# A change to a kernel

A Trainium2 kernel in Tile. Each change is traced through the code before it is run; then its result is given, and at the end why.

## The inputs

From the reference program:

~~~python
D_MODEL = 2048
BATCH = 1
SEQ = 256
DEPTH = 2
GRID_W = 64
CTX_LEN = 256
HD = 64
H_A = 8
D_A = H_A * HD
H_B = 12
HKV_B = 4
D_B = H_B * HD
KV_B = HKV_B * HD
H_C = 6
NOPE_C = 128
ROPE_DIM = 64
QK_C = NOPE_C + ROPE_DIM
V_C = 128
D_C = H_C * V_C
Q_LORA = 768
KV_LORA = 512
D_MIX = D_A + D_B + D_C
N_IN = 3 * D_A + D_B + 2 * KV_B + Q_LORA + KV_LORA + ROPE_DIM + D_MIX
NA_ROWS = 8
NA_COLS = 16
SW_WINDOW = 128
SW_BLOCK = 128
Q_BLOCK = 128
ROPE_BASE = 10000.0
ADA_SCALE = 0.5
EPS = 1e-6
NEG_INF = -1e30
DEPTH_2 = 1
MEM_LEN = 256
SG_CHUNK = 128
SG_GROUPS = 8
SG_WIDTH = D_MODEL // 2
SG_GROUP_DIM = SG_WIDTH // SG_GROUPS
GLA_HEADS = 4
GLA_DK = D_MODEL // 2
GLA_DV = D_MODEL
GLA_HEAD_K = GLA_DK // GLA_HEADS
GLA_HEAD_V = GLA_DV // GLA_HEADS
GLA_GATE_RANK = 16
GLA_TAU = 16.0
GLA_CHUNK = 64
GLA_LOG_DECAY_MIN = -1.0
XA_HEADS = 4
XA_HEAD_DIM = 128
XA_WIDTH = XA_HEADS * XA_HEAD_DIM
D_FF = 5632
CONV_WIDTH = 3
_drawn_inputs = setup_inputs
def setup_inputs(seed=0):
    out = dict(first_inputs(seed))
    for name, value in second_inputs(seed + 1).items():
        if name != "x":
            out[name + "_2"] = value
    return out
def setup_inputs(seed=0):
    import zlib
    import numpy as np
    out = dict(_drawn_inputs(seed))
    spreads = {}
    factors = {'norm_w': 8.0,
     'b_ada': 8.0,
     'qn_a': 8.0,
     'kn_a': 8.0,
     'rpb_a': 8.0,
     'qn_b': 8.0,
     'kn_b': 8.0,
     'sink_b': 8.0,
     'qa_norm': 8.0,
     'kva_norm': 8.0,
     'w_qb': 2.855,
     'qn_c': 8.0,
     'kn_c': 8.0,
     'sg_ln_b_2': 64.0,
     'ffn_conv_b_2': 31.608,
     'pre_norm_mix_2': 7.51,
     'sg_ln_g_2': 8.0,
     'sg_b_2': 8.0,
     'gla_w_gate2_2': 8.0,
     'gla_b_gate_2': 24.45,
     'gla_norm_g_2': 8.0,
     'post_norm_mix_2': 8.0,
     'pre_norm_xa_2': 8.0,
     'mem_norm_g_2': 8.0,
     'post_norm_xa_2': 8.0,
     'pre_norm_ffn_2': 8.0,
     'post_norm_ffn_2': 8.0}
    for name, (base, spread) in spreads.items():
        noise = np.random.default_rng([zlib.crc32(name.encode()), seed]).standard_normal(out[name].shape)
        drawn = base * np.exp(spread * noise) if base else spread * noise
        out[name] = __import__('jax').numpy.asarray(drawn.astype(out[name].dtype))
    for name, factor in factors.items():
        out[name] = (out[name] * factor).astype(out[name].dtype)
    return out
~~~

## The kernel

This version passes the check below. Parts that the changes do not touch are left out, as marked.

~~~python
import math
from contextlib import ExitStack
import numpy as np
import concourse.bass as bass
import concourse.tile as tile
from concourse import mybir
from concourse._compat import with_exitstack
from concourse.masks import make_identity
F32 = mybir.dt.float32
F32R = mybir.dt.float32r
AF = mybir.ActivationFunctionType
OP = mybir.AluOpType
# ... lines 13 to 16 left out
D = 2048
NKT = D // 128
# ... lines 19 to 44 left out
def _cs(name, n):
    CS[name] = (sum(v[1] for v in CS.values()), n)
# ... lines 47 to 49 left out
NCS = sum(v[1] for v in CS.values())
def constants():
    out = np.zeros((128, NCS), np.float32)
    p = np.arange(128)
    def put(name, v):
        a, n = CS[name]
        out[:, a:a + n] = v
    put("flip", (p[:, None] // 64 == p[None] // 64) & (p[:, None] % 64 == 63 - p[None] % 64))
    qc, kc = 63 - p % 64, np.arange(64)
    st = np.clip(qc - 8, 0, 48)
    put("amask", np.where((kc[None] >= st[:, None]) & (kc[None] < st[:, None] + 16), 0.0, NEG))
    put("bm0", np.where(p[None] <= p[:, None], 0.0, NEG))
    put("bm1", np.where(p[None] >= p[:, None], 0.0, NEG))
# ... lines 63 to 66 left out
    ang = np.concatenate([ar, ar, ac, ac], -1).astype(np.float32)
    sgn = np.repeat(np.float32([-1, 1, -1, 1]), 16)
    put("cos", np.cos(ang).astype(np.float32).reshape(2, 128, 64).transpose(1, 0, 2).reshape(128, 128))
    put("sin", (np.sin(ang).astype(np.float32) * sgn).reshape(2, 128, 64).transpose(1, 0, 2).reshape(128, 128))
    same = p[:, None] // 64 == p[None] // 64
    put("tri", same & (p[:, None] <= p[None]))
    put("stri", same & (p[:, None] > p[None]))
    return out
_Z = [[(4160 + 512 * j, 512)] for j in range(4)]
_N512 = lambda n, first=0: [[(first + 512 * j, 512)] for j in range(n)]
CHUNKS = {
# ... lines 78 to 85 stand in the diff
    "xa_wq_2": (D, _N512(1)), "xa_wk_2": (D, _N512(1)), "xa_wv_2": (D, _N512(1)), "xa_wo_2": (512, _N512(4)),
    "ffn_w_up_2": (D, [[(256 * b, 256), (DFF + 256 * b, 256)] for b in range(22)]),
    "ffn_w_down_2": (DFF, _N512(4)),
}
for _l in range(2):
    CHUNKS[f"w_qb{_l}"] = (768, [[(384 * j, 384)] for j in range(3)])
    CHUNKS[f"w_kvb{_l}"] = (512, _N512(3))
    CHUNKS[f"w_out{_l}"] = (D, _N512(4))
PARTS = [(0, 2), (2, 2), (4, 4), (8, 4), (12, 4)]
def packed(name, w):
    rows, chunks = CHUNKS[name]
    out = []
    for ch in chunks:
        x = np.concatenate([w[:, c:c + n] for c, n in ch], axis=1)
        out.append(x.reshape(rows // 256, 2, 128, -1).transpose(0, 2, 1, 3).ravel())
    return np.concatenate(out)
def packed_ada(w):
    x = w[0].reshape(16, 128, 3, D)
    out = [x[:, :, :2, 128 * k0:128 * (k0 + n)].ravel() for k0, n in PARTS]
    for l, n in [(0, n) for n in range(8, 12)] + [(1, n) for n in range(12)]:
        out.append(w[l][:, 512 * n:512 * n + 512].ravel())
    return np.concatenate(out)
class Weights:
    def __init__(self, ap, name):
        self.ap, self.at, o = ap, {}, 0
        rows, chunks = CHUNKS[name]
        for ch in chunks:
            self.at[tuple(ch)] = o
            o += rows * sum(n for _, n in ch)
    def block(self, k0, pieces):
        n = sum(m for _, m in pieces)
        return n, bass.AP(tensor=self.ap.tensor, offset=self.ap.offset + self.at[tuple(pieces)] + k0 * 128 * n,
# ... lines 118 to 120 left out
        self.T, self.n, self.make, self.per, self.units = T, n, make, 512 // T, []
# ... lines 122 to 139 left out
class K:
    rate = urate = 1.0
    lag, lag2 = (wait,), ()
    def __init__(self, ctx, tc, a):
# ... lines 144 to 148 left out
        self.const = ctx.enter_context(tc.tile_pool(name="const", bufs=1))
        self.str = ctx.enter_context(tc.tile_pool(name="stream", bufs=3))
        self.up = ctx.enter_context(tc.tile_pool(name="units", bufs=1))
        self.sm = ctx.enter_context(tc.tile_pool(name="small", bufs=8))
        self.ps = ctx.enter_context(tc.tile_pool(name="psum", bufs=1, space=bass.MemoryType.PSUM))
# ... lines 154 to 158 left out
        self.ident = self.const.tile([128, 128], F32, name="ident")
# ... lines 160 to 164 left out
    def v(self, name, i=0, n=1):
        a = VT[name][0] + i
        return self.vt[:, a:a + n]
# ... lines 168 to 173 left out
    def U(self, name, dt=F32):
        return self.up.tile([128, 512], dt, name=self.name(name), tag="U", bufs=UNITS)
# ... lines 176 to 179 left out
    def psum(self, tag, name="p"):
        return self.ps.tile([128, 512], F32, name=self.name(f"{name}{tag}"), tag=tag,
                            bufs={"d": 4, "s": 2, "t": 1, "o": 1}[tag])
    def small(self, n=16):
        return self.sm.tile([128, 16], F32, name=self.name("sm"), tag="s", bufs=40)[:, :n]
    def push(self, *stages):
        self.jobs.append((self.asked, list(stages)))
    def urge(self, first, then=()):
        new = [*first, *([wait] * HOLD if then else []), *then]
        self.urgent += new
        self.asked += len(new)
# ... lines 191 to 221 left out
    def rstd(self, ss, n, count):
        nc = self.nc
        ms, r = self.small(n), self.small(n)
# ... lines 225 to 227 left out
    def copy(self, out, in_, scale=None):
        nc = self.nc
        self.alt = (self.alt + 1) % 3
        if self.alt:
            if scale is None:
                nc.scalar.activation(out, in_, AF.Copy)
            elif isinstance(scale, float):
                nc.scalar.activation(out, in_, AF.Copy, scale=scale)
            else:
                nc.scalar.activation(out, in_, AF.Identity, scale=scale)
        elif scale is None:
            nc.vector.tensor_copy(out, in_)
        else:
            nc.vector.tensor_scalar(out, in_, scale, None, op0=OP.mult)
    def split(self, hi, lo, src):
        self.nc.scalar.activation(hi, src, AF.Copy)
        self.nc.vector.tensor_sub(lo, src, hi.bitcast(F32))
    def halves(self, src, new=None):
        hi, lo = (new or self.U)("hi", dt=F32R), (new or self.U)("lo", dt=F32R)
        n = src.shape[-1]
        self.split(hi[:, :n], lo[:, :n], src)
        return hi, lo
    def w(self, name):
        return Weights(self.a[name], name)
    def weights(self, w, k0, pieces):
        nc = self.nc
        raw = self.str.tile([128, 2, 512], F32, name=self.name("raw"), tag="raw", bufs=3)
        n, src = w.block(k0, pieces)
        nc.sync.dma_start(raw[:, :, :n], src)
        out = []
        for j in range(2):
            hi = self.str.tile([128, 512], F32R, name=self.name("hi"), tag="hi", bufs=4)
            lo = self.str.tile([128, 512], F32R, name=self.name("lo"), tag="lo", bufs=4)
# ... lines 261 to 267 stand in the diff
        for i in range(0, len(kts), 2):
            ks = kts[i:i + 2]
            wt = self.weights(w, ks[0], pieces)
            for (hi, lo), kt in zip(wt, ks):
# ... lines 272 to 283 stand in the diff
        nt = sum(p[1] for p in pieces) // 128
        banks = [self.psum("d", what) for _ in range(-(-nt // per))]
        for k0 in range(0, nk, 2):
            for j, (hi, lo) in enumerate(self.weights(w, k0, pieces)):
                kt = k0 + j
                xh, xl = act.part(kt, 0), act.part(kt, 1)
                for c in range(nt):
                    s = slice(c * 128, c * 128 + 128)
                    p = banks[c // per][:, c % per * T:c % per * T + T]
                    nc.tensor.matmul(p, lhsT=hi[:, s], rhs=xh, start=kt == 0 and c % per == 0, stop=False,
                                     skip_group_check=True)
                    nc.tensor.matmul(p, lhsT=hi[:, s], rhs=xl, start=False, stop=False, skip_group_check=True)
                    nc.tensor.matmul(p, lhsT=lo[:, s], rhs=xh, start=False, stop=kt == nk - 1, skip_group_check=True)
                self.tick()
        evac(banks)
    def sumsq(self, tiles):
        nc = self.nc
        ss, out = self.small(len(tiles)), self.small(1)
        for i, t in enumerate(tiles):
            scr = self.temp("scr")
            nc.scalar.activation(scr[:, :t.shape[-1]], t, AF.Square, accum_out=ss[:, i:i + 1])
# ... lines 305 to 308 left out
    def unit(self, T, ks, src, gain=None, rb=None, shift=None, new=None):
        nc = self.nc
        n = len(ks) * T
        pt = self.psum("s", "tr")
        for j, kt in enumerate(ks):
            for t in range(T // 128):
                o = j * T + t * 128
                nc.tensor.transpose(pt[:, o:o + 128], src(kt, t), self.ident)
# ... lines 317 to 330 left out
    def rows(self, r, out):
        nc = self.nc
        n = 128 * len(r)
        pt = self.psum("t", "rb")
# ... lines 335 to 339 left out
    def normT(self, X, gain, shift=None, ss=None, now=False):
        T = 128 * len(X)
# ... lines 342 to 354 left out
    def scores(self, qk, nk, bias=None, mask=None, sink=None):
# ... lines 356 to 370 left out
        P = self.temp("P", tag="P", bufs=3)
# ... lines 372 to 378 left out
    def turn(self, P, nk, PT, q):
        pt = self.psum("t", "pT")
# ... lines 381 to 387 left out
    def values(self, parts, nk):
        nc = self.nc
        po = self.psum("o", "o")
# ... lines 391 to 397 left out
class Block1(K):
# ... lines 399 to 408 left out
    def finish_ada(self, l, k0, n):
        nc = self.nc
        t = self.adaT[l]
        for s in range(2):
            sh, sc = t[:, 0, s, k0:k0 + n], t[:, 1, s, k0:k0 + n]
# ... lines 414 to 416 left out
    def ada_pe(self, k0, n, cst, done):
# ... lines 418 to 420 left out
        st = {}
# ... lines 422 to 438 left out
        def end():
            sb = self.temp("ada")
            nc.scalar.activation(sb[:, :W], st[0][:, :W], AF.Copy)
            pt = self.psum("t", "ada")
# ... lines 443 to 452 left out
    def ada_steps(self, l, n, streams):
        nc = self.nc
        w = self.a["w_ada"]
        st = {}
# ... lines 457 to 472 left out
        def end():
            pt = self.psum("t", "ad")
# ... lines 475 to 478 left out
            k0, ns = n % 4 * 4, len(streams)
# ... lines 480 to 487 left out
    def gate(self, l, s, n):
        nc = self.nc
        t = self.adaT[l]
        pt = self.psum("t", "gate")
# ... lines 492 to 498 left out
    def rope_tables(self, l):
# ... lines 500 to 507 left out
        for i, n in enumerate(("qb", "kb", "qc", "kc")):
# ... lines 509 to 515 left out
            for t in range(2):
                for h in range(2):
                    nc.gpsimd.tensor_tensor(So[:, t, :, h], sv[:, t, :, h], gv[:, :, 1 - h], op=OP.mult)
# ... lines 519 to 524 left out
        nc.vector.tensor_scalar(self.nsink, self.sink, -1.0, None, op0=OP.mult)
    def rope(self, out, x, which, t):
        nc = self.nc
        C, S = self.rt[which]
        H = x.shape[1]
        tmp = self.temp("rt")[:, :H * 64]
        hs = x.ap[1][0]
        sw = bass.AP(tensor=x.tensor, offset=x.offset + 16, ap=[list(x.ap[0]), [hs, H], [32, 2], [-16, 2], [1, 16]])
        nc.vector.tensor_tensor(tmp.rearrange("p (n b h d) -> p n b h d", n=H, b=2, h=2), sw,
                                S[:, t].rearrange("p (b h d) -> p b h d", b=2, h=2)[:, None].to_broadcast(
                                    [128, H, 2, 2, 16]), op=OP.mult)
        nc.vector.tensor_tensor(out, x, C[:, None, t].to_broadcast([128, H, 64]), op=OP.mult)
        nc.gpsimd.tensor_tensor(out, out, tmp.rearrange("p (n d) -> p n d", n=H), op=OP.add)
    def head_rstd(self, x, dim, extra=None):
        nc = self.nc
        H, d = x.shape[1], x.shape[2]
        sv = self.temp("sq")[:, :H * d].rearrange("p (n d) -> p n d", n=H)
        nc.scalar.activation(sv, x, AF.Square)
        ss = self.small(H)
        nc.vector.tensor_reduce(ss, sv, op=OP.add, axis=AX.X)
        if extra is not None:
            nc.vector.tensor_scalar(ss, ss, extra, None, op0=OP.add)
# ... lines 547 to 552 stand in the diff
        per = 512 // W
        def go(i0):
            u = self.U("T")
            pt = self.psum("s", "toT")
            for i in range(i0, min(i0 + per, len(rows))):
                b = (i - i0) * W
                for t in cols:
                    nc.tensor.transpose(pt[:, b + t * 128:b + t * 128 + 128], rows[i](t), self.ident)
                for s in range(2):
                    if 2 * s in cols:
                        a = slice(b + s * 256, b + s * 256 + 256)
                        self.copy(u[:, a], pt[:, a], scales[i](s))
                put(i, u[:, b:b + W])
        return [lambda i0=i0: go(i0) for i0 in range(0, len(rows), per)]
    def layer(self, l, h, hl, hcols, qcols, x_get, x_put):
        nc, a = self.nc, self.a
        both = hcols == qcols
        w_in = self.w(f"w_in{l}")
        KTS = list(range(NKT))
# ... lines 572 to 587 stand in the diff
            self.copy(V["va", t], ps)
        def vb_part(t, ps):
            if ("vb", t // 2) not in V:
                V["vb", t // 2] = self.U("vb")
            self.copy(V["vb", t // 2][:, t % 2 * 256:t % 2 * 256 + 256], ps)
        def cq_part(o):
            def f(t, ps):
                x = self.B("cqx", bufs=4, cols=256) if o == 0 else self.N("cq")
                self.copy(x[:, :ps.shape[-1]], ps)
                N.setdefault(("cq", t), []).append(x[:, :ps.shape[-1]])
            return f
        def ckv_part(o):
            def f(t, ps):
                n = min(512 - o, ps.shape[-1])
                if ("ckv", t) not in N:
                    N["ckv", t] = [self.N("ckv")]
                self.copy(N["ckv", t][0][:, o:o + n], ps[:, :n])
                if n < ps.shape[-1]:
                    N["kpe", t] = self.B("kpe", bufs=4, cols=64)
                    self.copy(N["kpe", t], ps[:, n:])
            return f
        def multi(*fs):
            def f(t, ps):
                o = 0
                for n, g in fs:
# ... lines 613 to 665 stand in the diff
            n = sum(x.shape[-1] for x in N[seg, cols[0]])
            def norm(t):
                xs = N.pop((seg, t))
                r = self.rstd(self.sumsq(xs), 1, n)
                for x in xs:
                    nc.vector.tensor_scalar(x, x, r, None, op0=OP.mult)
                src[t] = [x[:, k:k + 128] for x in xs for k in range(0, x.shape[-1], 128)]
            self.urge([lambda t=t: norm(t) for t in cols])
            Tl = 128 * len(cols)
            pl = 512 // Tl
            lora[seg] = Act(Tl, n // 128, lambda u: self.unit(
                Tl, [u * pl + i for i in range(pl)], lambda kt, t: src[cols[t]][kt],
                lambda kt, s: self.v(f"{gname}{l}", kt)))
        def proc_kpe():
            def go(t):
                x = N.pop(("kpe", t))
                kss[t] = self.B("kss", bufs=4, cols=1)
                nc.scalar.activation(self.temp("sq")[:, :64], x, AF.Square, accum_out=kss[t])
                kpr[t] = self.B("kpr", bufs=4, cols=64)
                if t < 2:
                    self.rope(kpr[t][:, None, :], x[:, None, :], "kc", t)
                else:
                    nc.vector.tensor_tensor(kpr[t], x, self.kcg, op=OP.mult)
            self.urge([lambda t=t: go(t) for t in hcols])
        def keys(s):
            return (0, 512, (0, 1, 2, 3)) if s == 0 else (256, 256, (2, 3))
        def job_ab(g, m, s):
            k0, nk, kts = keys(s)
            PTs, P = {}, {}
            def first(hd, q):
# ... lines 696 to 702 stand in the diff
                        rp = a["rp"]
                        for r in range(2):
                            base = ((l * 8 + hd) * 15 + 7 - (2 * t + r)) * 128
                            nc.gpsimd.dma_start(Hv[64 * r:64 * r + 64], bass.AP(
                                tensor=rp.tensor, offset=rp.offset + base, ap=[[1, 64], [128, 4], [1, 64]]))
                        nc.gpsimd.tensor_tensor(Hv, Hv, self.c("amask")[:, None, :].to_broadcast([128, 4, 64]),
# ... lines 709 to 721 stand in the diff
                self.turn(P.pop((hd, q)), nk, PTs[hd], q)
            def val(hd, kt):
                if g == "a":
                    return V["va", kt][:, hd * 64:hd * 64 + 64]
                o = kt % 2 * 256 + hd // 3 * 64
                return V["vb", kt // 2][:, o:o + 64]
            def end():
                po = self.values([(64 * i, PTs[2 * m + i], [val(2 * m + i, kt) for kt in kts]) for i in range(2)], nk)
                ct = m if g == "a" else 4 + m
                self.copy(Y(ct)[:, 256 * s:256 * s + 256], po)
                ready.add((ct, s))
            for hd in (2 * m, 2 * m + 1):
                for q in range(2):
                    st = [lambda hd=hd, q=q: first(hd, q), *self.lag, lambda hd=hd, q=q: second(hd, q)]
                    self.push(*st, *([*self.lag2, end] if hd % 2 and q else []))
        def job_c(hd, s):
            k0, nk, kts = keys(s)
            j, po = hd // 2, hd % 2 * 64
            st, P = {}, {}
            def first(q):
                tt = slice((2 * s + q) * 128, (2 * s + q) * 128 + 128)
                ks = slice(k0, k0 + nk)
                P[q] = self.scores([(Q["c", hd][:, tt], KK["c", hd][:, ks]),
                                    (Q["cr", j][po:po + 64, tt], KK["cr", j][po:po + 64, ks])], nk)
            def second(q):
                if q == 0:
                    st[0] = self.PT(nk)
                self.turn(P.pop(q), nk, st[0], q)
            def end():
                vs = [V[kt // 2, j][:, kt % 2 * 256 + hd % 2 * 128:kt % 2 * 256 + hd % 2 * 128 + 128] for kt in kts]
                p = self.values([(0, st[0], vs)], nk)
                ct = 10 + hd
                o = ct % per * T + 256 * s
                nc.vector.tensor_mul(Y(ct)[:, 256 * s:256 * s + 256], p, Zu[ct // per][:, o:o + 256])
                ready.add((ct, s))
            self.push(lambda: first(0), *self.lag, lambda: second(0))
            self.push(lambda: first(1), *self.lag, lambda: second(1), *self.lag2, end)
        def z_chunk(ct0):
            def evac(banks):
                for i, p in enumerate(banks):
                    u = ct0 // per + i
                    if u * per >= 10:
                        Zu[u] = self.U("Z")
                        nc.scalar.activation(Zu[u], p, AF.Silu)
                        continue
                    assert all((u * per + k, s) in ready for k in range(per) for s in streams)
                    x = self.temp("sz")
# ... lines 769 to 796 stand in the diff
            lora_norm("cq", qcols, "qa_norm")
            dn([(3584, 288)], hcols, ckv_part(0), "ckv")
            dn([(3872, 288)], hcols, ckv_part(288), "ckv")
            lora_norm("ckv", hcols, "kva_norm")
            proc_kpe()
            z_chunk(12)
# ... lines 803 to 825 stand in the diff
            z_chunk(8)
        qsc = 192.0 ** -0.5
        wq, wk = self.w(f"w_qb{l}"), self.w(f"w_kvb{l}")
        def c_put(kind, j):
            def put(i, x):
                (Q if kind == "q" else KK)[("c", 2 * j + i) if i < 2 else ("cr", j)] = x
            return put
        def c_q(j):
            self.dense(lora["cq"], list(range(6)), wq, [(384 * j, 384)], qcols, to_nat("qc"), what=f"L{l}qc")
            src = {}
            xs = {t: N.pop(("qc", t)) for t in qcols}
            def norm(t):
                x = src[t] = xs[t]
                xv = x[:, :384].rearrange("p (n d) -> p n d", n=2)
                r = self.head_rstd(xv, 192)
                o = x[:, 384:512].rearrange("p (n d) -> p n d", n=2)
                y = self.temp("rq")[:, :128].rearrange("p (n d) -> p n d", n=2) if t < 2 else o
                for b, e, z in ((0, 128, xv[:, :, 0:128]), (128, 192, y)):
                    nc.vector.tensor_tensor(z, xv[:, :, b:e], r[:, :, None].to_broadcast([128, 2, e - b]), op=OP.mult)
                if t < 2:
                    self.rope(o, y, "qc", t)
            gn, gr = self.gains[l, "qcn"], self.gains[l, "qcr"]
            self.urge([lambda t=t: norm(t) for t in qcols],
                      self.toT([lambda t: src[t][:, 0:128], lambda t: src[t][:, 192:320], lambda t: src[t][:, 384:512]],
                               qcols, [lambda s: gn, lambda s: gn, lambda s: gr if s else qsc], c_put("q", j)))
        def c_k(j):
            def evac(t, ps):
                x = N["kc", t] = self.N("kc")
                pv = ps.rearrange("p (n d) -> p n d", n=2)
                self.copy(x[:, :256].rearrange("p (n d) -> p n d", n=2), pv[:, :, 0:128])
                if (t // 2, j) not in V:
                    V[t // 2, j] = self.U("vc")
                self.copy(V[t // 2, j][:, t % 2 * 256:t % 2 * 256 + 256].rearrange("p (n d) -> p n d", n=2),
                          pv[:, :, 128:256])
            self.dense(lora["ckv"], list(range(4)), wk, [(512 * j, 512)], hcols, evac, what=f"L{l}kc")
            src = {}
            xs = {t: N.pop(("kc", t)) for t in hcols}
            def norm(t):
                x = src[t] = xs[t]
                xv = x[:, :256].rearrange("p (n d) -> p n d", n=2)
                r = self.head_rstd(xv, 192, extra=kss[t])
                nc.vector.tensor_tensor(xv, xv, r[:, :, None].to_broadcast([128, 2, 128]), op=OP.mult)
                for i in range(2):
                    nc.vector.tensor_scalar(x[:, 256 + 64 * i:320 + 64 * i], kpr[t], r[:, i:i + 1], None, op0=OP.mult)
# ... lines 870 to 889 left out
        for j in range(4):
            def evac(t, ps):
                s = t // 2
                tmp = self.temp("ot")
                nc.vector.tensor_tensor(tmp, ps, G_[s, j], op=OP.mult)
                src = x_get(t, j)
                xo[t, j] = x_put(t, j)
                (nc.vector if j == 3 else nc.gpsimd).tensor_tensor(xo[t, j], src, tmp, op=OP.add)
                if j == 0:
                    ss[t] = self.small(4)
                nc.scalar.activation(self.temp("sq"), xo[t, j], AF.Square, accum_out=ss[t][:, j:j + 1])
                if both and s == 0:
                    nc.gpsimd.dma_start(self.spill[t * 128:t * 128 + 128, j * 512:j * 512 + 512], xo[t, j])
# ... lines 903 to 912 left out
    def first_products(self, h, w, chunks):
        h.limit = 0
        def steps(i):
            k0, n = PARTS[i]
# ... lines 917 to 923 left out
        for i, (k0, n) in enumerate(PARTS):
# ... lines 925 to 928 left out
            for pieces, put, dst in chunks:
                evac = put if i == 0 else lambda t, ps: self.nc.vector.tensor_add(dst(t), dst(t), ps)
# ... lines 931 to 933 left out
    def block1(self):
        nc, a, tc = self.nc, self.a, self.tc
        with ExitStack() as es:
            self.bp = es.enter_context(tc.tile_pool(name="blk1", bufs=1))
            X = []
# ... lines 939 to 960 left out
            self.spill = es.enter_context(tc.tile_pool(name="spill", bufs=1, space=bass.MemoryType.DRAM)).tile(
                [256, D], F32, name="x1d")
            def xget(l):
                def f(t, j):
                    u = self.B("xo", tag="raw2", bufs=3)
                    src = (a["x" if t < 2 else "ctx"][0], self.spill)[l]
                    nc.gpsimd.dma_start(u, src[t % 2 * 128:t % 2 * 128 + 128, j * 512:j * 512 + 512])
                    return u
# ... lines 969 to 974 left out
            hl = self.normT(X[:2], *mod(1, 0), ss=ss[:2])
# ... lines 976 to 984 left out
class Block2(Block1):
# ... lines 986 to 995 left out
    def post(self, X, off, out=None):
# ... lines 997 to 1000 left out
        def evac(j):
            def f(t, ps):
                nc.scalar.activation(self.temp("sq"), ps, AF.Square, accum_out=ss[t][:, j:j + 1])
                y[t, j] = self.U("y")
                nc.vector.tensor_mul(y[t, j], ps, g[j])
            return f
# ... lines 1007 to 1027 left out
    def mixer(self, X, ss):
# ... lines 1029 to 1031 left out
        KTS = list(range(NKT))
# ... lines 1033 to 1049 left out
            def f(t, ps):
                if (t, j) not in vs:
                    vs[t, j] = self.U("vs")
                nc.scalar.activation(vs[t, j][:, o:o + ps.shape[-1]], ps, AF.Gelu)
# ... lines 1054 to 1058 left out
        def rank():
            for t in T2:
                pt = self.psum("t", "glr")
# ... lines 1062 to 1078 left out
        self.dense(h, KTS, w, [(8192, 16), (1536, 248)], T2, e_first, what="glr")
# ... lines 1080 to 1084 left out
        self.dense(h, KTS, w, [(1784, 264)], T2, vs_part(1, 248), what="vs")
        ec, en, eb = {}, {}, {}
        dec = self.B("dec", bufs=1, cols=32).rearrange("p (d c) -> p d c", d=8)
        def exps(ch):
# ... lines 1089 to 1091 left out
            pt = self.psum("s", "ex")
# ... lines 1093 to 1100 left out
        for _ in range(14):
            self.push(wait)
        for ch in range(8):
            self.push(lambda ch=ch: exps(ch))
        self.dense(h, KTS, w, [(1024, 512)], T2, vs_part(0, 0), what="vs")
# ... lines 1106 to 1120 left out
        def sg_mix(u):
            pt = self.psum("s", "sg")
# ... lines 1123 to 1136 left out
        V = {}
        def e_v(j):
            def f(t, ps):
                V[t, j] = self.U("v")
                self.copy(V[t, j], ps)
# ... lines 1142 to 1158 left out
        def gla(hd):
            qa, ka, kb = ec[hd], en[hd], eb[hd]
            at = self.B("gat")
            st = {}
            def inner():
# ... lines 1164 to 1178 left out
                for d in range(2):
                    o = d * 256
                    nc.scalar.activation(kb[:, o:o + 64], kb[:, o:o + 64], AF.Identity, scale=dec[:, 2 * hd + d, 1:2])
                    nc.scalar.activation(qa[:, o + 192:o + 256], qa[:, o + 192:o + 256], AF.Identity,
                                         scale=dec[:, 2 * hd + d, 2:3])
# ... lines 1184 to 1190 left out
            def values(half):
                po = self.psum("o", "glv")
# ... lines 1193 to 1202 left out
            def norm():
                pn = self.psum("t", "gln")
                for t in T2:
                    for i in range(4):
                        o = i % 2 * 256 + t * 128
                        nc.tensor.matmul(pn[:, t:t + 1], lhsT=st["sq", i // 2][:, o:o + 128], rhs=self.ones[:, 0:1],
                                         start=i == 0, stop=i == 3, skip_group_check=True)
                r = self.rstd(pn[:, 0:2], 2, 512)
                st["r"] = r
            def scale():
# ... lines 1213 to 1217 left out
        for hd in range(4):
# ... lines 1219 to 1245 left out
                def f(banks):
                    for b, p in enumerate(banks):
                        sg[i, b] = self.B("sig", bufs=4)
                        nc.scalar.activation(sg[i, b], p, AF.Sigmoid)
                return f
            def e_p(i):
                def f(banks):
                    for b, p in enumerate(banks):
                        nc.vector.tensor_mul(sg[i, b], p, sg[i, b])
                        if i:
                            x = sg[0, b]
                            nc.vector.tensor_add(x, x, sg[1, b])
                            new = None if n == 0 else lambda name, dt: self.B(name, tag="mT", bufs=12, dt=dt)
                            mT.append(self.halves(x, new))
# ... lines 1260 to 1274 left out
    def memory(self):
        X = []
# ... lines 1277 to 1281 left out
    def cross(self, X, ss, M):
        nc, a = self.nc, self.a
        T2 = [0, 1]
        KTS = list(range(NKT))
        Kt, Q, V, o = [], [], {}, {}
# ... lines 1287 to 1301 left out
        def job(hd, q):
            P = {}
            b = hd % 2 * 256
            def first():
# ... lines 1306 to 1311 left out
        for hd in range(4):
# ... lines 1313 to 1329 left out
    def ffn(self, X, ss, out):
# ... lines 1331 to 1333 left out
        for b in range(22):
            def evac(banks):
                c = {}
                for g, p in enumerate(banks):
                    c[g] = self.B("cv", bufs=4)
                    for i in range(2):
                        ct = g * 44 + 2 * b + i
                        s, d = p[:, i * 256:i * 256 + 256], c[g][:, i * 256:i * 256 + 256]
                        nc.scalar.activation(d, s, AF.Identity, scale=self.v("cw2", ct), bias=self.v("cb", ct))
                        nc.vector.scalar_tensor_tensor(d[:, 1:], s[:, :255], self.v("cw1", ct), d[:, 1:],
                                                       op0=OP.mult, op1=OP.add)
                        nc.vector.scalar_tensor_tensor(d[:, 2:], s[:, :254], self.v("cw0", ct), d[:, 2:],
                                                       op0=OP.mult, op1=OP.add)
                nc.scalar.activation(c[0], c[0], AF.Gelu_apprx_tanh)
                nc.vector.tensor_mul(c[0], c[0], c[1])
                new = (lambda name, dt: self.B(name, tag="act", bufs=16, dt=dt)) if b < 8 else None
                units.append(self.halves(c[0], new))
# ... lines 1351 to 1406 left out
def kernel(**inputs):
# ... lines 1408 to 1416 left out
    outs = [nc.dram_tensor(f"out_{i}_dram", s, _mybir.dt.from_np(np.dtype(d)), kind="ExternalOutput").ap()
# ... lines 1418 to 1422 left out
~~~

## The check

Each version is built for the chip and then run in the instruction-level simulator with its race detector on. The run must end, and the outputs must be finite and agree with the reference within bounds. A version can fail by a data race, a semaphore race, a deadlock, NaN or inf, wrong values, a read of memory that it has not written, or a refusal by the build. The simulator fills memory that was never written with NaN and refuses most reads of bytes that still belong to an earlier tile. Tile gives a tile its slot at its first write; tiles of one tag take their slots in the order in which the code first writes them, while other ready work may be reordered; a deadlock over slots is found when the kernel is built.

## Change 1, to the kernel above

~~~diff
--- before.py
+++ after.py
@@ -78,8 +78,8 @@
     "w_in0": (D, [[(1024, 512)], [(0, 256), (512, 256)], [(256, 256), (768, 256)], [(2560, 512)],
                   [(1536, 384), (2304, 128)], [(1920, 384), (2432, 128)], [(3072, 512)], [(3584, 288)],
                   [(3872, 288)]] + _Z),
-    "w_in1": (D, [[(0, 512)], [(512, 512)], [(1024, 512)], [(2304, 512)], [(3584, 288)], [(3872, 288)],
-                  [(1536, 384)], [(1920, 384)], [(2816, 256)], [(3072, 512)]] + _Z),
+    "w_in1": (D, [[(2816, 256)], [(1024, 512)], [(0, 256), (512, 256)], [(256, 256), (768, 256)], [(2304, 512)],
+                  [(3584, 288)], [(3872, 288)], [(1536, 384)], [(1920, 384)], [(3072, 512)]] + _Z),
     "w_in_2": (D, [[(8192, 16), (1536, 248)], [(1784, 264)], [(1024, 512)]] + _N512(2) + _N512(12, 2048)
                + _N512(8, 8208)),
     "w_proj_a_2": (1024, _N512(4)), "w_proj_b_2": (D, _N512(4)), "w_out_2": (D, _N512(4)),
@@ -261,7 +261,7 @@
             self.split(hi[:, :n], lo[:, :n], raw[:, j, :n])
             out.append((hi, lo))
         return out
-    def dense(self, act, kts, w, pieces, cols, evac, what="d"):
+    def dense(self, act, kts, w, pieces, cols, evac, what="d", skip={}):
         nc = self.nc
         n = sum(p[1] for p in pieces)
         ps = {t: self.psum("d", what) for t in cols}
@@ -272,12 +272,13 @@
                 first, last = kt == kts[0], kt == kts[-1]
                 for t in cols:
                     xh, xl = act.tok(kt, t)
-                    nc.tensor.matmul(ps[t][:, :n], lhsT=xh, rhs=hi[:, :n], start=first, stop=False)
-                    nc.tensor.matmul(ps[t][:, :n], lhsT=xh, rhs=lo[:, :n], start=False, stop=False)
-                    nc.tensor.matmul(ps[t][:, :n], lhsT=xl, rhs=hi[:, :n], start=False, stop=last)
+                    a = slice(skip.get(t, 0), n)
+                    nc.tensor.matmul(ps[t][:, a], lhsT=xh, rhs=hi[:, a], start=first, stop=False)
+                    nc.tensor.matmul(ps[t][:, a], lhsT=xh, rhs=lo[:, a], start=False, stop=False)
+                    nc.tensor.matmul(ps[t][:, a], lhsT=xl, rhs=hi[:, a], start=False, stop=last)
                 self.tick()
         for t in cols:
-            evac(t, ps[t][:, :n])
+            evac(t, ps[t][:, skip.get(t, 0):n], *([skip[t]] if t in skip else []))
     def denseT(self, act, w, pieces, evac, what="e"):
         nc = self.nc
         T, per, nk = act.T, act.per, act.n
@@ -547,6 +548,30 @@
         return self.rstd(ss, H, dim)
     def N(self, name):
         return self.B(name, tag="N", bufs=8)
+    def stacked(self, src, cols, scales, outs, pars, low=None):
+        nc = self.nc
+        pt = self.psum("s", "st")
+        for i, t in enumerate(cols):
+            nc.tensor.transpose(pt[:, i * 128:i * 128 + 128], src(t), self.ident)
+        n = 128 * len(cols)
+        parts = [(slice(0, n), scales[0])] if len(scales) == 1 else [(slice(0, 256), scales[0]),
+                                                                     (slice(256, n), scales[1])]
+        half = lambda x: slice(64 * x, 64 * x + 64)
+        for i, (out, par) in enumerate(zip(outs, pars)):
+            dst = out[half(1 - par)] if low is None else low[half(i)]
+            for a, sc in parts:
+                x = pt[half(i), a]
+                for h in [par] if low is None else [0, 1]:
+                    if sc is None or isinstance(sc, float):
+                        nc.scalar.activation(out[half(h), a], x, AF.Copy, scale=1.0 if sc is None else sc)
+                    else:
+                        nc.scalar.activation(out[half(h), a], x, AF.Identity, scale=sc[half(i)])
+                hi = out[half(par), a].bitcast(F32)
+                if sc is None:
+                    nc.vector.tensor_sub(dst[:, a], x, hi)
+                else:
+                    nc.vector.scalar_tensor_tensor(dst[:, a], x, sc if isinstance(sc, float) else sc[half(par)], hi,
+                                                   op0=OP.mult, op1=OP.subtract)
     def toT(self, rows, cols, scales, put):
         nc = self.nc
         W = 512 if max(cols) > 1 else 256
@@ -572,16 +597,16 @@
         T = 128 * len(qcols)
         per = 512 // T
         streams = [0, 1] if both else [0]
-        N, V, Q, KK, Yu, Zu = {}, {}, {}, {}, {}, {}
+        N, V, Q, KK, KL, Yu, Zu = {}, {}, {}, {}, {}, {}, {}
         ready = set()
         def Y(ct):
             if ct // per not in Yu:
                 Yu[ct // per] = self.U("Y")
             return Yu[ct // per][:, ct % per * T:ct % per * T + T]
         def to_nat(key):
-            def f(t, ps):
-                N[key, t] = self.N(key)
-                self.copy(N[key, t][:, :ps.shape[-1]], ps)
+            def f(t, ps, o=0):
+                x = N[key, t] = self.N(key)
+                self.copy(x[:, o:o + ps.shape[-1]], ps)
             return f
         def to_va(t, ps):
             V["va", t] = self.U("va")
@@ -613,53 +638,51 @@
                     g(t, ps[:, o:o + n])
                     o += n
             return f
-        def b_evac(key, nq, nk):
-            def f(t, ps):
-                x = N[key, t] = self.N(key)
-                self.copy(x[:, :nq * 64].rearrange("p (g c d) -> p g c d", g=3, c=2),
-                          ps[:, :nq * 64].rearrange("p (c g d) -> p g c d", g=3, c=2))
-                if nk:
-                    self.copy(x[:, nq * 64:(nq + nk) * 64], ps[:, nq * 64:])
-            return f
         def normed(x, n):
             xv = x[:, :n * 64].rearrange("p (n d) -> p n d", n=n)
             r = self.head_rstd(xv, 64)
             nc.vector.tensor_tensor(xv, xv, r[:, :, None].to_broadcast([128, n, 64]), op=OP.mult)
             return xv
-        def place(g, kinds):
-            def put(i, x):
-                (Q if kinds[i][0] == "q" else KK)[g, kinds[i][1]] = x
-            return put
         def pairs(src, n):
             return [lambda t, i=i: src[t][:, i * 128:i * 128 + 128] for i in range(n)]
-        def proc_a(key, cols, kinds):
-            src = {}
-            def norm(t):
-                src[t] = N.pop((key, t))
-                normed(src[t], 2 * len(kinds))
-            g = {"q": self.gains[l, "qa"], "k": self.gains[l, "ka"]}
-            self.urge([lambda t=t: norm(t) for t in cols],
-                      self.toT(pairs(src, len(kinds)), cols, [lambda s, k=k: g[k] for k, _ in kinds],
-                               place("a", kinds)))
-        def proc_b(key, cols, kinds):
-            src = {}
-            nq = sum(k == "q" for k, _ in kinds)
-            nk = len(kinds)
-            def norm(t):
-                x = N.pop((key, t))
-                xv = normed(x, 2 * nk)
-                if t < 2:
-                    o = self.N("ro")
-                    ov = o.rearrange("p (n d) -> p n d", n=8)
-                    if nq:
-                        self.rope(ov[:, :2 * nq], xv[:, :2 * nq], "qb", t)
-                    if nq < nk:
-                        self.rope(ov[:, 2 * nq:2 * nk], xv[:, 2 * nq:], "kb", t)
-                    x = o
-                src[t] = x
-            sc = {"q": lambda s: self.gains[l, "qb"] if s else 0.125, "k": lambda s: self.v(f"kn_b{l}") if s else None}
-            self.urge([lambda t=t: norm(t) for t in cols],
-                      self.toT(pairs(src, nk), cols, [sc[k] for k, _ in kinds], place("b", kinds)))
+        def pair(key, i):
+            return lambda t: N[key, t][:, i * 64:i * 64 + 128]
+        def q_stack(g, key, m, i, cols, scales):
+            def go():
+                for hd in (2 * m, 2 * m + 1):
+                    if T == 512 or hd % 2 == 0:
+                        u = self.U("q", dt=F32R)
+                    Q[g, hd] = u[:, :T] if hd % 2 == 0 else u[:, 512 - T:]
+                self.stacked(pair(key, i), cols, scales, [Q[g, 2 * m], Q[g, 2 * m + 1]],
+                             [(h // 3 if g == "b" else h) % 2 for h in (2 * m, 2 * m + 1)])
+            return go
+        def k_stack(g, key, m, i, scales):
+            def go():
+                KL[g, m] = self.U("kl", dt=F32R)
+                for k in range(2):
+                    KK[g, 2 * m + k] = self.U("k", dt=F32R)
+                self.stacked(pair(key, i), hcols, scales, [KK[g, 2 * m], KK[g, 2 * m + 1]], [0, 1], KL[g, m])
+            return go
+        def norm_b(key, t, nq, nk):
+            x = N[key, t]
+            xv = normed(x, nq + nk)
+            if t < 2:
+                o = N[key, t] = self.N("ro")
+                ov = o.rearrange("p (n d) -> p n d", n=8)
+                if nq:
+                    self.rope(ov[:, :nq], xv[:, :nq], "qb", t)
+                if nk:
+                    self.rope(ov[:, nq:nq + nk], xv[:, nq:], "kb", t)
+        gq, gk = self.gains[l, "qb"], self.v(f"kn_b{l}")
+        q_sc, k_sc = ([0.125, gq] if both else [0.125]), [None, gk]
+        def stages(fs):
+            for f in fs:
+                self.push(f)
+        def attend(job, makes, ms):
+            for i, m in enumerate(ms):
+                if i + 1 < len(ms):
+                    stages(makes[i + 1])
+                queue(job, [m])
         lora, kpr, kss = {}, {}, {}
         def lora_norm(seg, cols, gname):
             src = {}
@@ -696,7 +719,6 @@
                 t = 2 * s + q
                 kw = {}
                 if g == "a":
-                    qi, po, ki = hd // 2, hd % 2 * 64, hd // 2
                     if s == 0:
                         H = self.B("H", bufs=2, cols=256)
                         Hv = H.rearrange("p (a b) -> p a b", a=4)
@@ -709,13 +731,13 @@
                                                 op=OP.add)
                         kw["bias"] = H
                 else:
-                    kv = hd // 3
-                    qi, po, ki = kv // 2 * 3 + hd % 3, kv % 2 * 64, kv // 2
                     kw["sink"] = (self.sink[:, hd:hd + 1], self.nsink[:, hd:hd + 1])
                     if s == 0:
                         kw["mask"] = (128, self.c("bm0")) if t == 0 else (0, self.c("bm1"))
-                P[hd, q] = self.scores([(Q[g, qi][po:po + 64, t * 128:t * 128 + 128],
-                                         KK[g, ki][po:po + 64, k0:k0 + nk])], nk, **kw)
+                kv = hd // 3 if g == "b" else hd
+                r = slice(kv % 2 * 64, kv % 2 * 64 + 64)
+                x, ks = Q[g, hd][:, t * 128:t * 128 + 128], slice(k0, k0 + nk)
+                P[hd, q] = self.scores([(x, KK[g, kv][:, ks]), (x[r], KL[g, kv // 2][r, ks])], nk, **kw)
             def second(hd, q):
                 if q == 0:
                     PTs[hd] = self.PT(nk)
@@ -769,28 +791,39 @@
                     nc.scalar.activation(x, p, AF.Silu)
                     nc.vector.tensor_mul(Yu[u], Yu[u], x)
             self.denseT(hl, w_in, [(4160 + 128 * ct0, 512)], evac, what=f"L{l}z")
-        def dn(pieces, cols, evac, what):
-            self.dense(h if cols == hcols else hl, KTS, w_in, pieces, cols, evac, what=f"L{l}{what}")
+        def dn(pieces, cols, evac, what, skip={}):
+            self.dense(h if cols == hcols else hl, KTS, w_in, pieces, cols, evac, what=f"L{l}{what}", skip=skip)
         def queue(job, ms):
             for m in ms:
                 for s in streams:
                     job(m, s)
         ja, jb = (lambda m, s: job_ab("a", m, s)), (lambda m, s: job_ab("b", m, s))
+        A = lambda i: [(256 * i, 256), (512 + 256 * i, 256)]
+        a_sc = [self.gains[l, "qa"]], [self.gains[l, "ka"]]
+        def group_a():
+            makes = []
+            for m in range(4):
+                q = q_stack("a", f"a{m // 2}", m, m % 2 * 2, qcols, a_sc[0])
+                makes.append([q, k_stack("a", f"a{m // 2}", m, 4 + m % 2 * 2, a_sc[1])])
+            def norm(i, t):
+                x = N[f"a{i}", t]
+                normed(x if t in qcols else x[:, 256:], 8 if t in qcols else 4)
+            self.urge([lambda t=t: norm(0, t) for t in hcols], makes[0])
+            self.urge([lambda t=t: norm(1, t) for t in hcols])
+            attend(ja, makes, range(4))
         if both:
-            A = lambda i: [(256 * i, 256), (512 + 256 * i, 256)]
-            kinds = lambda i: [("q", 2 * i), ("q", 2 * i + 1), ("k", 2 * i), ("k", 2 * i + 1)]
             self.first_products(h, w_in, [([(1024, 512)], to_va, lambda t: V["va", t]),
                                           (A(0), to_nat("a0"), lambda t: N["a0", t]),
                                           (A(1), to_nat("a1"), lambda t: N["a1", t])])
             self.rope_tables(l)
-            for i in range(2):
-                proc_a(f"a{i}", hcols, kinds(i))
-            queue(ja, range(4))
+            group_a()
             dn([(2560, 512)], hcols, multi((256, vb_part), (256, cq_part(0))), "vb")
             for i in range(2):
-                dn([(1536 + 384 * i, 384), (2304 + 128 * i, 128)], hcols, b_evac(f"b{i}", 6, 2), "b")
-                proc_b(f"b{i}", hcols, [("q", 3 * i), ("q", 3 * i + 1), ("q", 3 * i + 2), ("k", i)])
-                queue(jb, range(3 * i, 3 * i + 3))
+                dn([(1536 + 384 * i, 384), (2304 + 128 * i, 128)], hcols, to_nat(f"b{i}"), "b")
+                makes = [[q_stack("b", f"b{i}", 3 * i + k, 2 * k, hcols, q_sc)] for k in range(3)]
+                self.urge([lambda t=t, i=i: norm_b(f"b{i}", t, 6, 2) for t in hcols],
+                          [k_stack("b", f"b{i}", i, 6, k_sc)] + makes[0])
+                attend(jb, makes, range(3 * i, 3 * i + 3))
                 if i == 0:
                     z_chunk(0)
             dn([(3072, 512)], hcols, cq_part(256), "cq")
@@ -803,23 +836,23 @@
             z_chunk(4)
             z_chunk(8)
         else:
-            dn([(0, 512)], qcols, to_nat("qa"), "qa")
-            proc_a("qa", qcols, [("q", i) for i in range(4)])
-            dn([(512, 512)], hcols, to_nat("ka"), "ka")
-            proc_a("ka", hcols, [("k", i) for i in range(4)])
+            dn([(2816, 256)], qcols, cq_part(0), "cq")
             dn([(1024, 512)], hcols, to_va, "va")
+            for i in range(2):
+                dn(A(i), hcols, to_nat(f"a{i}"), "a", {2: 256, 3: 256})
+            group_a()
             dn([(2304, 512)], hcols, multi((256, to_nat("kb")), (256, vb_part)), "kb")
-            proc_b("kb", hcols, [("k", 0), ("k", 1)])
+            self.urge([lambda t=t: norm_b("kb", t, 0, 4) for t in hcols])
             dn([(3584, 288)], hcols, ckv_part(0), "ckv")
             dn([(3872, 288)], hcols, ckv_part(288), "ckv")
             lora_norm("ckv", hcols, "kva_norm")
             proc_kpe()
-            queue(ja, range(4))
+            ks = [k_stack("b", "kb", i, 2 * i, k_sc) for i in range(2)]
             for i in range(2):
-                dn([(1536 + 384 * i, 384)], qcols, b_evac(f"qb{i}", 6, 0), "qb")
-                proc_b(f"qb{i}", qcols, [("q", 3 * i + k) for k in range(3)])
-                queue(jb, range(3 * i, 3 * i + 3))
-            dn([(2816, 256)], qcols, cq_part(0), "cq")
+                dn([(1536 + 384 * i, 384)], qcols, to_nat(f"qb{i}"), "qb")
+                makes = [[q_stack("b", f"qb{i}", 3 * i + k, 2 * k, qcols, q_sc)] for k in range(3)]
+                self.urge([lambda t=t, i=i: norm_b(f"qb{i}", t, 6, 0) for t in qcols], [ks[i]] + makes[0])
+                attend(jb, makes, range(3 * i, 3 * i + 3))
             dn([(3072, 512)], qcols, cq_part(256), "cq")
             lora_norm("cq", qcols, "qa_norm")
             z_chunk(12)
~~~

### Trace

1. Hunks, in order.
 - `w_in1` chunk list: DRAM packing order, now with (0,256)+(512,256) style chunks.
 - `dense`: new `skip`, a column slice on the "d" banks, and an extra evac argument.
 - `stacked`: one PSUM "s" tile, ACT and DVE writes into F32R units, across partition halves.
 - `to_nat`: offset `o`. New dict `KL`.
 - `b_evac`, `place`, `proc_a`, `proc_b` removed. `pair`, `q_stack`, `k_stack`, `norm_b`, `attend` added: tags "U", "N" (bufs=8) and "s".
 - `job_ab`: scores from (Q, KK) on 128 rows and (x[r], KL) on 64 rows.
 - `dn` gains `skip`; `group_a` is new; both layer branches are reordered.

2. Packing. `Weights.block` looks up `self.at[tuple(pieces)]`. Layer 1 asks for [(2816,256)], [(1024,512)], A(0)=[(0,256),(512,256)], A(1)=[(256,256),(768,256)], [(2304,512)], [(3584,288)], [(3872,288)], [(1536,384)], [(1920,384)], [(3072,512)] and the z chunks. Each is a key in the new list. Closed.

3. `skip`. For t=2 the matmuls write `ps[t][:, 256:512]`, and evac gets `ps[t][:, 256:n]` with 256. `to_nat` then writes x[:, 256:512], so x[:, :256] stays unwritten. Does anything read it? `norm` uses `x[:, 256:]` with 4 heads for t outside qcols. `q_stack` transposes only t in qcols, and `k_stack` reads columns from (4+0)*64=256 or 384. Nothing reads the unwritten half.

4. Arithmetic of `stacked`. For q with par=0, the hi part goes to rows 0-63 and lo to rows 64-127. KK holds k-hi in both halves, so the 128-row product is (qhi+qlo)·khi. x[r] is the par half, hi, against KL rows of kv%2, which hold k-lo. That gives the three terms.
 Heads of b: m=1 has heads 2 and 3, pars (0,1), kv 0 and 1. m=2 has heads 4 and 5, pars (1,1), kv 1. `r` uses the same parity. K columns: layer 0 has k at 6*64=384, i=6; layer 1 has kb at 0 and 128. All agree.

5. Operands of `stacked`. The DVE op has `x` in PSUM, one PSUM input only. `hi` and `sc[half(par)]` are SBUF and both start at half(par), so the different-quadrant rule for two SBUF inputs in the Trainium skill's VectorE page is not met. ACT uses `sc[half(i)]` with x at half(i). The gain was already applied to two stacked heads through one [128,1] column, which fits a gain repeated in both halves. No fault appears here.

6. `gq`, `a_sc` are now read from `self.gains[l, ...]` before `self.rope_tables(l)`. The lines that fill `gains` are left out. The key carries l, unlike `self.rt` and `self.sink`, which suggests an earlier fill; this stays open but weak.

7. Tag "N": `return self.B(name, tag="N", bufs=8)`. Previously `proc_*` transposed a chunk soon after its norm, which ended the tile. Now N tiles live until the last `stacked` that reads them. Layer 0: a0 4 + a1 4 = 8. b0's four take a0's slots after makes[1], which is first in the job queue. `ro` for b0 needs a1 slots, free after makes[3]. Could that come too late? `z_chunk(0)` asserts that all a jobs are ready 48 ticks after group a; the old code met this while starting later, so the job rate is over three stages a tick. makes[3] sits near stage 56 of about 110, thus before b0's 32nd tick by that estimate. Later, b0's surviving four (two `ro`, two raw) plus b1's four make 8, and cq and ckv follow once b is consumed. Layer 0 appears to fit.

8. Layer 1, counted by hand. Order of first writes in "N": a0 ×4, a1 ×4, kb ×4, `ro` ×2, ckv ×4, qb0 ×2.
 - kb: `norm_b("kb", t, 0, 4)` replaces t=0,1 by `ro`; the two raw ones end there. Live: ro0, ro1, raw2, raw3 = 4 tiles. Their readers are `ks = [k_stack("b", "kb", i, 2 * i, k_sc) for i in range(2)]`, and both ks[0] (columns 0-127) and ks[1] (columns 128-255) read all four.
 - ckv: `N["ckv", t] = [self.N("ckv")]` for four t gives 4 tiles. `lora_norm` scales them in place and keeps slices in `src`; they are read by `self.unit(...)` inside `Act(...)`.
 - Sum: 4 + 4 = 8, every slot. All of a0 and a1 is already gone in this count.

9. Next comes `dn([(1536, 384)], qcols, to_nat("qb0"), "qb")`, whose evac writes a ninth N tile. Which slot can come free?
 - kb: only after ks[1]. ks[0] is urged after qb0; `[ks[i]] + makes[0]` puts ks[1] after qb1's dense and norm. ks[1] transposes into a PSUM "s" tile whose first write comes after that of `q_stack` for qb0, and that reads N["qb0", t] (as `ro`).
 - ckv: only after the lora units are built. The printed users of `lora["ckv"]` are `self.dense(lora["ckv"], ...)` in `c_k`, which is defined after the branch and so runs after qb0, qb1, cq and the branch's z chunks. `lora_norm` itself urges only the norms and makes no unit; the Act class body is left out, but its `make` is handed over as a callable and nothing printed calls it earlier.

10. Is it only a stall that reordering cures? The chain is: the qb0 evac needs an N slot; the slot needs ks[1]'s transposes; those need their place in the "s" order behind q_stack of qb0; that needs qb0's norm, which needs the qb0 evac. The ckv route goes through c_k's units, also "s" tiles (`pt = self.psum("s", "tr")`), behind the same q_stack. Also, qb1's N tiles come after qb0's in tag order. Both routes close into a cycle, independent of tick rate.

11. Did the old order hold this? Old: kb was transposed right after its norm by `proc_b`, so at qb0 the live set was ckv 4 + qb0 2 + ro 2 = 8, exactly the bound. The change keeps kb's four in addition, making the demand at least 9. Moving `cq_part(0)` to the front helps nothing here: it writes "cqx", not "N".

12. Remaining places: U demand rises (KL, per-head q and k), but UNITS is left out, so no total is formed. `Q`, `KK`, `KL` keys are set in stages urged or pushed before the job.

13. Weighing: arithmetic, skip and operands hold up. The slot cycle in "N" of layer 1 is met on every schedule if the lora units are lazy, as the printed lines indicate, and it would be found while building. The forecast is a deadlock over slots, with the unseen Act body the main doubt.

Verdict before the run: it deadlocks (chance of passing: 14 in 100).

### Result

The version deadlocked.

~~~text
DeadlockException: Deadlock detected!
Tile xo_4224_17960 (needed by I-17961, InstDMACopy from kernel.py::1000) is waiting for a slot of tag 'raw2' of pool 'blk1' (bufs=3); all of that tag's slots are held by xo_4166_17749, xo_4171_17758, xo_4220_17952.
Tile qb0_3297_14069 (needed by I-14070, InstActivation from kernel.py::233) is waiting for a slot of tag 'N' of pool 'blk1' (bufs=8); all of that tag's slots are held by ckv_3110_13312, ckv_3111_13314, ckv_3112_13316, ckv_3113_13318, kb_2976_12730, kb_2978_12734, ro_2992_12772, ro_2998_12798.
Tile L1cqd_3399_14466 (needed by I-14478, InstMatmult from kernel.py::276) is waiting for a slot of tag 'd' of pool 'psum' (bufs=4); all of that tag's slots are held by L1qbd_3217_13817, L1qbd_3218_13818, L1qbd_3299_14073, L1qbd_3300_14074.
Tile hi_3440_14606 (needed by I-14608, InstActivation from kernel.py::243) is waiting for a slot of tag 'hi' of pool 'stream' (bufs=4); all of that tag's slots are held by hi_3402_14470, hi_3404_14474, hi_3425_14542, hi_3427_14546.
Tile raw_3482_14793 (needed by I-14794, InstDMACopy from kernel.py::256) is waiting for a slot of tag 'raw' of pool 'stream' (bufs=3); all of that tag's slots are held by raw_3439_14604, raw_3452_14666, raw_3472_14754.
If the tiles on a line above must be live at the same time, raise bufs= for their tag or give some of them another tag.
  line 1452, in kernel: with _tile.TileContext(nc) as tc:
~~~

## Trying a fix

Steps 8 to 10 found it: qb0_3297 waits for tag 'N' (bufs=8), held by four ckv, two kb and two ro tiles. The repair must trace both kb stacks before qb0's q_stack; roping in place also removes the separate ro claims.

~~~diff
--- before.py
+++ after.py
@@ -668,10 +668,8 @@
             xv = normed(x, nq + nk)
             if t < 2:
-                o = N[key, t] = self.N("ro")
-                ov = o.rearrange("p (n d) -> p n d", n=8)
                 if nq:
-                    self.rope(ov[:, :nq], xv[:, :nq], "qb", t)
+                    self.rope(xv[:, :nq], xv[:, :nq], "qb", t)
                 if nk:
-                    self.rope(ov[:, nq:nq + nk], xv[:, nq:], "kb", t)
+                    self.rope(xv[:, nq:], xv[:, nq:], "kb", t)
         gq, gk = self.gains[l, "qb"], self.v(f"kn_b{l}")
         q_sc, k_sc = ([0.125, gq] if both else [0.125]), [None, gk]
@@ -848,9 +846,9 @@
             lora_norm("ckv", hcols, "kva_norm")
             proc_kpe()
-            ks = [k_stack("b", "kb", i, 2 * i, k_sc) for i in range(2)]
+            self.urge([k_stack("b", "kb", i, 2 * i, k_sc) for i in range(2)])
             for i in range(2):
                 dn([(1536 + 384 * i, 384)], qcols, to_nat(f"qb{i}"), "qb")
                 makes = [[q_stack("b", f"qb{i}", 3 * i + k, 2 * k, qcols, q_sc)] for k in range(3)]
-                self.urge([lambda t=t, i=i: norm_b(f"qb{i}", t, 6, 0) for t in qcols], [ks[i]] + makes[0])
+                self.urge([lambda t=t, i=i: norm_b(f"qb{i}", t, 6, 0) for t in qcols], makes[0])
                 attend(jb, makes, range(3 * i, 3 * i + 3))
             dn([(3072, 512)], qcols, cq_part(256), "cq")
~~~

Both kb stacks now precede qb0's transposes, so their four N slots return; ckv four, qb0 two and qb1 two make eight, with no ro. `rope` reads the swapped halves into `tmp` before overwriting its input, so in-place use is sound. Three U tiles of the second stack live earlier, and UNITS is not printed. A later cycle, over cq or over U, could have been hidden; passing is still the likelier outcome. Chance of passing: 70 in 100.

The patched version passed the check.

The run confirms that this patch cures the fault for the check; the patched version was not run on a chip. "must trace both kb stacks" is too strong: the message also allows more `bufs=` or another tag. Roping in place was not tested alone, and ckv four, qb0 two and two `ro` would also make eight. Six kb U tiles are written earlier, which gives up their deferral.

## Why change 1 failed

The rule that decides the case comes from the message and the stated first-write order: a write that needs a slot cannot wait on a release whose own work stands behind that write. Before the change, `proc_b("kb", ...)` urged the norm and `toT` together, so the last reads of the kb tiles were urged ahead of qb0's dense.

On a chip. The build stops while the instructions are being ordered, so no program exists and nothing reaches a chip.

The trace in hindsight. Steps 8 to 10 decided it. Steps 9 and 10 hold for the kb route: in the urged list `[ks[i]] + makes[0]`, ks[0] precedes qb0's first q_stack, but ks[1], the last reader of the kb tiles, comes after it. The ckv release rested on the left-out Act body; the message settles that all four were still held. Step 7's stage estimate was a guess; the message names no layer-0 'N' tile. The `gains` fill in step 6 stays on left-out lines, but the patched version keeps those reads and passed.

To carry over. When a change defers the last read of tiles in a shared tag, list the tiles live at each later first write of that tag. Where they fill its slots, check that at least one of them can be released without work that waits, through data or the order of first writes, for the write that needs the slot.
